# A change to a kernel

A Trainium2 kernel in raw Bass. Each change is traced through the code before it is run; then its result is given, and at the end why.

## The inputs

From the reference program:

~~~python
D_MODEL = 1024
BATCH = 1
SEQ = 2048
DEPTH = 2
DEC_BATCH = 8
DEC_SEQ = 1
PAST_LEN = 16384
PAGE_SIZE = 128
MIX_WIDTH = D_MODEL
GLA_WIDTH = MIX_WIDTH // 2
RET_WIDTH = MIX_WIDTH - GLA_WIDTH
GLA_HEADS = 4
GLA_DV = GLA_WIDTH // GLA_HEADS
GLA_DK = GLA_DV // 2
GLA_RANK = 16
GLA_GATE_TAU = 16.0
RET_HEADS = 4
RET_DV = RET_WIDTH // RET_HEADS
RET_DK = RET_DV // 2
IN_COLS = (2 * GLA_HEADS * GLA_DK + 2 * GLA_WIDTH + GLA_RANK
           + 2 * RET_HEADS * RET_DK + 2 * RET_WIDTH)
CHUNK = 64
ROPE_BASE = 10000.0
EPS = 1e-6
GN_EPS = 1e-5
kernel_name = 'hymba_gla_retnet_hybrid_step'
F32 = jnp.float32
_drawn_inputs = setup_inputs
def setup_inputs(seed: int = 0) -> dict:
    key = jax.random.key(seed)
    ks = jax.random.split(key, 14)
    nrm = jax.random.normal
    return {
        'x_prompt': nrm(ks[0], (BATCH, SEQ, D_MODEL), F32),
        'x_sample': nrm(ks[1], (DEC_BATCH, DEC_SEQ, D_MODEL), F32),
        'state_gla': nrm(ks[2], (DEPTH, DEC_BATCH, GLA_HEADS, GLA_DK, GLA_DV), F32),
        'state_ret': nrm(ks[3], (DEPTH, DEC_BATCH, RET_HEADS, RET_DK, RET_DV), F32),
        'norm_w': 1.0 + 0.05 * nrm(ks[4], (DEPTH, D_MODEL), F32),
        'w_in': nrm(ks[5], (DEPTH, D_MODEL, IN_COLS), F32) * D_MODEL ** -0.5,
        'gla_w2': nrm(ks[6], (DEPTH, GLA_RANK, GLA_HEADS * GLA_DK), F32) * GLA_RANK ** -0.5,
        'gla_b': 0.1 * nrm(ks[7], (DEPTH, GLA_HEADS * GLA_DK), F32),
        'gla_norm_w': 1.0 + 0.05 * nrm(ks[8], (DEPTH, GLA_DV), F32),
        'ret_norm_w': 1.0 + 0.05 * nrm(ks[9], (DEPTH, RET_WIDTH), F32),
        'ret_norm_b': 0.02 * nrm(ks[10], (DEPTH, RET_WIDTH), F32),
        'w_out': nrm(ks[11], (DEPTH, MIX_WIDTH, D_MODEL), F32) * MIX_WIDTH ** -0.5,
        'final_norm_w': 1.0 + 0.05 * nrm(ks[12], (D_MODEL,), F32),
    }
def setup_inputs(seed=0):
    import zlib
    import numpy as np
    out = dict(_drawn_inputs(seed))
    spreads = {}
    factors = {'ret_norm_b': 5.104}
    for name, (base, spread) in spreads.items():
        noise = np.random.default_rng([zlib.crc32(name.encode()), seed]).standard_normal(out[name].shape)
        drawn = base * np.exp(spread * noise) if base else spread * noise
        out[name] = __import__('jax').numpy.asarray(drawn.astype(out[name].dtype))
    for name, factor in factors.items():
        out[name] = (out[name] * factor).astype(out[name].dtype)
    return out
~~~

## The kernel

This version passes the check below. Parts that the changes do not touch are left out, as marked.

~~~python
import itertools
from contextlib import ExitStack
import numpy as np
import concourse.bass as bass
from concourse import mybir
D, SEQ, DEPTH, DECB, PAST = 1024, 2048, 2, 8, 16384
HEADS, DK, DV, RANK = 4, 64, 128, 16
EPS, GN_EPS, TAU, ROPE_BASE = 1e-6, 1e-5, 16.0, 10000.0
TOK = 128
BLK = 512
TPB = BLK // TOK
NBLK = SEQ // BLK
# ... lines 13 to 26 left out
    def __init__(self, sem, per, base=0):
        self.sem, self.per, self.base = sem, per, base
    def at(self, n, k):
        return n * self.per + (self.base + k)
def build(nc, d):
# ... lines 32 to 34 left out
    with ctx:
# ... lines 36 to 50 left out
        y_t = region[:, 0:4096].rearrange("p (t n) -> p t n", t=TPB)
        g_t = region[:, 4096:6144].rearrange("p (h n) -> p h n", h=HEADS)
        o_n = region[:, 6144:8192].rearrange("p (t n) -> p t n", t=TPB)
        yn = region[:, 4096:8192].rearrange("p (t n) -> p t n", t=TPB)
        k_t = region[:, 8192:9216].rearrange("p (i n) -> p i n", i=2)
        rope = sb("rope", [128, 2, BLK])
        ex = sb("ex", [128, 2, 2, BLK])
# ... lines 58 to 81 left out
        yrs = sb("yrs", [128, TPB])
# ... lines 83 to 127 left out
        x_in, nw_in, rope_in, res_in, fin_in = (
            Count(sem(n), k, base) for n, k, base in (("x_in", 64, -64), ("nw_in", 16, 0), ("rope_in", 16, 0), ("res_in", 64, 0), ("fin_in", 16, 0)))
        x_first = [sem(f"x_first{t}") for t in range(TPB)]
        stored = Count(sem("stored"), 64, base=16)
        state_in, state_out, st_saved = sem("state_in"), sem("state_out"), sem("st_saved")
        proj = Count(sem("proj"), 24)
        gate_x, cum_b = Count(sem("gate_x"), 2), Count(sem("cum_b"), 2)
# ... lines 135 to 137 left out
        lr_sb, gate_l, ex_sb, em_sb, ex_one = Count(sem("lr_sb"), 1), Count(sem("gate_l"), 6), Count(sem("ex_sb"), 4), Count(sem("em_sb"), 2), Count(sem("ex_one"), 2)
# ... lines 139 to 144 left out
        mix_sb, y_add, hlo_sb = Count(sem("mix_sb"), 8), Count(sem("y_add"), 8, base=8), Count(sem("hlo_sb"), 8)
        xstat, xn_sb, ystat, yn_sb = Count(sem("xstat"), 4), Count(sem("xn_sb"), 1), Count(sem("ystat"), 4), Count(sem("yn_sb"), 2)
        rstd_o, rstd_x, rstd_y, mlo_sb = Count(sem("rstd_o"), 8), Count(sem("rstd_x"), 1), Count(sem("rstd_y"), 1), Count(sem("mlo_sb"), 8)
        ya_sb, yw_sb = Count(sem("ya_sb"), 2), Count(sem("yw_sb"), 4)
# ... lines 149 to 162 left out
        def load_half(act, n, h):
            act.wait_ge(lo_done, n * 2 * SLOTS + (h + 1))
            cols = GATE // 2 if gate(h) else 512
            layer = min((n + h // (2 * SLOTS)) // NBLK, DEPTH - 1)
            row = layer * SLOTS + h // 2 % SLOTS
            act.dma_start(w_stage[:, h % RING, 0:cols], d["w_slots"][row, :, 512 * (h % 2):512 * (h % 2) + cols]).then_inc(w_loaded[h % RING], 16)
        def split_hi(act, n, h):
# ... lines 170 to 172 left out
            if gate(h):
                src = w_stage[:, h % RING, 0:GATE // 2].rearrange("p (k n) -> p k n", n=RANK)
                nc.scalar.activation(w_gate[:, h % 2 * 4:h % 2 * 4 + 4, 0:RANK], src, ACT.Copy).then_inc(hi_done, 1)
            else:
                c = slice(512 * (h % 2), 512 * (h % 2) + 512)
                nc.scalar.activation(w_hi[:, h // 2 % RING, c], w_stage[:, h % RING, :], ACT.Copy).then_inc(hi_done, 1)
# ... lines 179 to 189 left out
        def blocks(l, body):
            for b in range(NBLK):
                body(l, l * NBLK + b, min(b, 2))
# ... lines 193 to 197 left out
        def tile_stats(vec, buf, t, halves=(0, 1)):
# ... lines 199 to 211 left out
        def next_stats(vec, m, first=False):
# ... lines 213 to 225 left out
        def next_hi(act, m, k):
# ... lines 227 to 230 left out
            nc.scalar.activation(h4, (X if k % 2 == 0 else ATT)[:, :].rearrange("p (t n) -> p t n", t=TPB), ACT.Copy, scale=nw[:, k:k + 1]).then_inc(h_sb.sem, 1)
            act.wait_ge(h_sb.sem, h_sb.at(m, k + 1))
            nc.scalar.activation(h_hi[:, k, :].rearrange("p (t n) -> p t n", t=TPB), h4, ACT.Copy).then_inc(hhi_sb.sem, 1)
# ... lines 234 to 248 left out
        def _(sp):
            def window(n, w):
                sp.wait_ge(slot_used, n * SLOTS + (w + RING))
            def load_next(m, t):
                src = d["x_prompt"] if m < NBLK or m == DEPTH * NBLK else d["acts"]
                if src is d["acts"]:
                    sp.wait_ge(stored.sem, stored.at(m - NBLK + 1, 0))
                c = m % NBLK * BLK + t * TOK
# ... lines 257 to 259 left out
            def store_out(n, t):
                l, b = n // NBLK, n % NBLK
                rows = slice(b * BLK + t * TOK, b * BLK + t * TOK + TOK)
                if l < DEPTH - 1:
                    sp.wait_ge(y_add.sem, y_add.at(n, 4 + t + 1))
                    sp.dma_start(d["acts"][rows, :], y_t[:, t, :]).then_inc(stored.sem, 16)
                else:
                    if t < 2:
                        sp.wait_ge(yn_sb.sem, yn_sb.at(b, t + 1))
                    else:
                        sp.wait_ge(yw_sb.sem, yw_sb.at(b, 2 * t - 2))
                    sp.dma_start(d["y_prompt"][rows, :], yn[:, t, :]).then_inc(stored.sem, 16)
# ... lines 272 to 297 left out
            for n in range(DEPTH * NBLK):
                l, b = n // NBLK, n % NBLK
# ... lines 300 to 302 left out
                for w in range(20):
# ... lines 304 to 314 left out
                    if b == 1:
                        if w == 8:
                            sp.wait_ge(stored.sem, stored.at(n, 0))
# ... lines 318 to 332 left out
                if b == NBLK - 1 and l < DEPTH - 1:
                    sp.wait_ge(gate_x.sem, gate_x.at(n, 2))
                    sp.wait_ge(s_v.sem, s_v.at(l, V_LAST))
                    load_par(l + 1)
                sp.wait_ge(st_ps.sem, st_ps.at(n, 8))
                src = d["x_prompt"] if l == 0 else d["acts"]
                if b == 1:
                    sp.wait_ge(s_v.sem, s_v.at(l, V_SS[1]))
                for t in range(TPB):
                    window(n, 25 + t)
                    sp.dma_start(y_t[:, t, :], src[b * BLK + t * TOK:b * BLK + t * TOK + TOK, :]).then_inc(res_in.sem, 16)
                if b == 0:
                    save_v(l, 1)
                sp.wait_ge(sgla_sb.sem, sgla_sb.at(n, 9))
                if l == DEPTH - 1:
                    sp.dma_start(fin_w, d["fin_w"]).then_inc(fin_in.sem, 16)
                if b == NBLK - 1:
                    sp.wait_ge(sret_sb.sem, sret_sb.at(n, 4))
                    sp.dma_start(d["ret_p"][l, :, :], s_ret[:, :]).then_inc(st_saved, 16)
                    sp.wait_ge(sgla_sb.sem, sgla_sb.at(n, 9))
                    sp.dma_start(d["gla_p"][l, :, :], s_gla[:, :]).then_inc(st_saved, 16)
                if n == (DEPTH - 1) * NBLK + 2:
                    sp.wait_ge(s_v.sem, s_v.at(l, V_LAST))
                    sp.wait_ge(state_out, l * 64 + 64)
                    sp.dma_start(d["y_sample"], ys).then_inc(fin_out, 16)
            for t in range(TPB):
                store_out(DEPTH * NBLK - 1, t)
            sp.wait_ge(x_in.sem, x_in.at(DEPTH * NBLK, 64))
            sp.wait_ge(nw_in.sem, nw_in.at(DEPTH * NBLK, 16))
            sp.wait_ge(fin_out, 16)
            sp.wait_ge(st_saved, 16 * 2 * DEPTH + 32)
            sp.wait_ge(state_out, 16 * 4 * DEPTH)
            sp.wait_ge(stored.sem, stored.at(DEPTH * NBLK, 0))
        @block.gpsimd
        def _(pool):
            pool.memset(half[:, :], -0.5).then_inc(sets, 1)
            pool.memset(spare[:, 31:32], 0.0).then_inc(sets, 1)
            pool.memset(z_u[:, 0:64], 0.0).then_inc(sets, 1)
            pool.memset(lr_s[:, :], 1.0).then_inc(sets, 1)
            pool.memset(a_gla[:, :, :], 0.0).then_inc(sets, 1)
            for c, (s, credit) in enumerate(((lo_done, RING), (slot_used, RING), (stored.sem, 16), (y_add.sem, 8), (st_saved, 32))):
                pool.memset(tmp[:, 0, c:c + 1], 0.0).then_inc(s, credit)
            pool.wait_ge(sets, 5)
            def rsqrt(dst, src, s):
                pool.tensor_tensor(dst, src, half[0:dst.shape[0], 0:dst.shape[-1]], ALU.pow).then_inc(s, 1)
            def final_weight(n, i):
                b, t, c = n % NBLK, 2 + i // 2, slice(512 * (i % 2), 512 * (i % 2) + 512)
                pool.wait_ge(ya_sb.sem, ya_sb.at(b, i // 2 + 1))
                pool.wait_ge(fin_in.sem, fin_in.at(b, 16))
                pool.tensor_tensor(yn[:, t, c], yn[:, t, c], fin_w[:, c], ALU.mult).then_inc(yw_sb.sem, 1)
            pool.wait_ge(xstat.sem, xstat.at(0, 4))
            rsqrt(xrs[:, :], xvar[:, :], rstd_x.sem)
            pool.wait_ge(s_v.sem, s_v.at(0, 4 - 6))
            rsqrt(srs[:, :], svar[:, :], s_p.sem)
            for h in range(2 * AHEAD):
                split_lo(pool, 0, h)
            for l in range(DEPTH):
                def body(l, n, kind):
# ... lines 391 to 398 stand in the diff
                        for g, first in ((0, 10), (1, 22)):
                            t = w - first
                            if 0 <= t < TPB:
                                pool.wait_ge(ostat.sem, ostat.at(n, 3 * (t + 1) if g == 0 else 12 + 4 * (t + 1)))
                                rsqrt(rstd[:, t % 2, :], var[:, t % 2, :], rstd_o.sem)
                        if w == 19:
                            pool.wait_ge(xstat.sem, xstat.at(n + 1, 4))
                            rsqrt(xrs[:, :], xvar[:, :], rstd_x.sem)
                        if w in (19, 20, 21) and kind == 1:
                            pool.wait_ge(s_v.sem, s_v.at(l, V_VAR))
                            c = slice(22 * (w - 19), min(22 * (w - 19) + 22, 64))
                            rsqrt(rs_s[:, c], v_s[:, 0, c], s_p.sem)
                        if 15 <= w < 19:
                                t = w - 15
                                g = 4
                                pool.wait_ge(mhi_sb.sem, mhi_sb.at(n, t + 1))
                                pool.tensor_tensor(m_lo[:, g:g + 4, TOK * t:TOK * t + TOK], tmp[:, t % 2, :].rearrange("p (h n) -> p h n", h=4),
                                                   m_hi[:, g:g + 4, TOK * t:TOK * t + TOK].bitcast(f32), ALU.subtract).then_inc(mlo_sb.sem, 1)
                    if l == DEPTH - 1:
                        pool.wait_ge(ystat.sem, ystat.at(n % NBLK, 4))
                        rsqrt(yrs[:, :], xvar[:, :], rstd_y.sem)
                blocks(l, body)
            for i in range(4):
                final_weight(DEPTH * NBLK - 1, i)
        @block.tensor
        def _(pe):
            pe.wait_ge(const_in, 160)
            for k in range(KT):
                next_transpose(pe, 0, k)
            for l in range(DEPTH):
                def body(l, n, kind):
                    def hT_slot0():
                        pe.wait_ge(hlo_sb.sem, hlo_sb.at(n, 8))
                        if n == 0:
                            sample_transposed(l)
                        if kind == 0:
                            pe.wait_ge(par_in, l * 48 + 48)
                        wait_slot(pe, n, 0)
                        for k in range(KT):
                            r = slice(32 * (k % 4), 32 * (k % 4) + 32)
                            i = pe.matmul(ATT[r, :].rearrange("p (t n) -> p t n", t=TPB), wg[:, k, :], xn[:, :, 128 * k:128 * k + 128], start=(k < 4), stop=(k >= 4))
                        if kind == 0:
                            pe.wait_ge(s_v.sem, s_v.at(l, V_H))
                            for k in range(KT):
                                i = pe.matmul(X[0:16, 256:288], hs[:, k, :], w_gate[:, k, :], start=(k == 0), stop=(k == KT - 1))
                        i.then_inc(slot_used, 1)
                    def sample_transposed(l):
                        pe.wait_ge(s_v.sem, s_v.at(l, 0))
                        for k in range(KT):
                            i = pe.matmul(ST[:, 8 * k:8 * k + 8], xsn[:, 128 * k:128 * k + 128], ident[0:8, 0:8], start=True, stop=True)
                        i.then_inc(xs_t.sem, 1)
                    def unit_slot(u, s):
                        j = 1 + 4 * u + s
                        wait_slot(pe, n, j)
                        r = j % RING
# ... lines 454 to 495 left out
                    def free_sample_bank(u):
                        if u == 1:
                            pe.wait_ge(z_sb.sem, z_sb.at(l, 2))
                        elif u == 2:
                            pe.wait_ge(kn_sb.sem, kn_sb.at(n, 2))
                        elif u == 3:
                            pe.wait_ge(sret_sb.sem, sret_sb.at(n, 4))
                        elif u == 4:
                            pe.wait_ge(z_sb.sem, z_sb.at(l, 5))
                        elif u == 5:
# ... lines 506 to 560 left out
                    def free_bank(u, q):
                        if u == 0:
                            pe.wait_ge(y_add.sem, n * 8 + (4 + q + 1))
                        elif u == 1:
                            pe.wait_ge(q_raw.sem, q_raw.at(n, q + 1)) if q < 2 else pe.wait_ge(k_raw.sem, k_raw.at(n, q - 1))
                        elif u == 2:
                            pe.wait_ge(v_sb.sem, v_sb.at(n, q + 1))
                        elif u == 3:
                            pe.wait_ge(g_silu.sem, g_silu.at(n, q + 1))
                        elif u == 4:
                            pe.wait_ge(qk_gla.sem, qk_gla.at(n, q + 1))
                        elif u == 5:
                            pe.wait_ge(v_sb.sem, v_sb.at(n, 4 + q + 1))
                        elif u == 6:
                            pe.wait_ge(g_silu.sem, g_silu.at(n, 4 + q + 1))
                        else:
                            pe.wait_ge(y_add.sem, y_add.at(n, q + 1))
# ... lines 578 to 640 left out
                    def mixed_t(g, t):
# ... lines 642 to 649 left out
                        elif t < 2:
# ... lines 651 to 655 left out
                            pe.wait_ge(mix_sb.sem, mix_sb.at(n, 4 + t - 1))
                        for h in range(HEADS):
                            i = pe.transpose(dst[:, 128 * h:128 * h + 128], o_n[:, t, 128 * h:128 * h + 128], ident[:, :])
                        i.then_inc(mt_ps.sem, 1)
                    hT_slot0()
                    sample_work(0)
                    for w in range(1, SLOTS):
                        u, s = (w - 1) // 4, (w - 1) % 4
                        if u == 6 and s == 0:
                            pe.wait_ge(mlo_sb.sem, mlo_sb.at(n, 4))
                        unit_slot(u, s)
                        if w == 1:
                            for hf, dst in ((0, ATT), (1, OB)):
                                if hf == 0:
                                    pe.wait_ge(lr_sb.sem, lr_sb.at(n, 1))
                                elif kind == 2:
                                    pe.wait_ge(s_v.sem, s_v.at(l, V_X1))
                                for t2 in range(2):
                                    t = 2 * hf + t2
                                    i = pe.matmul(dst[:, 256 * t2:256 * t2 + 256], lr_t[:, TOK * t:TOK * t + TOK], w2b[:, :], start=True, stop=True)
                                i.then_inc(gate_x.sem, 1)
                        if w == 4:
                            for p, dst in ((0, ATT), (1, OB)):
                                pe.wait_ge(la_sb.sem, la_sb.at(n, 2))
                                for t in range(TPB):
                                    i = pe.matmul(dst[:, TOK * t:TOK * t + TOK], la[:, t, 128 * p:128 * p + 128], cum[:, :], start=True, stop=True)
                                i.then_inc(cum_b.sem, 1)
                        if w in (7, 19):
                            keys_natural(w // 19)
                        for g, first in ((0, 8), (1, 20)):
                            t = w - first
                            if 1 <= t <= TPB:
                                outputs(g, t - 1)
                            if 0 <= t < TPB:
                                scores(g, t)
                            if 1 <= t <= TPB:
                                state_update(g, t - 1)
                        if 13 <= w < 17:
                            mixed_t(0, w - 13)
                        if w in (25, 26):
                            mixed_t(1, 2 * (w - 25))
                            mixed_t(1, 2 * (w - 25) + 1)
                        if 27 <= w < 31:
                            for k in (2 * (w - 27), 2 * (w - 27) + 1):
                                if k == 0:
                                    pe.wait_ge(mix_sb.sem, mix_sb.at(n, 7))
                                if k == 1:
                                    pe.wait_ge(att_sb.sem, att_sb.at(n, 8))
                                    if kind == 0:
                                        pe.wait_ge(vn_sb.sem, vn_sb.at(l, 2))
                                next_transpose(pe, n + 1, k)
                        if w == 31 and n % NBLK == NBLK - 1 and l < DEPTH - 1:
                            pe.wait_ge(mix_sb.sem, mix_sb.at(n, 8))
                            sample_transposed(l + 1)
                        sample_work(w)
# ... lines 711 to 716 stand in the diff
            for h in range(2 * AHEAD):
                split_hi(act, 0, h)
                load_half(act, 0, h + 2)
            for k in range(KT):
                next_hi(act, 0, k)
            for l in range(DEPTH):
                def body(l, n, kind):
                    def z_out(w):
                        u = Z_READ.index(w)
                        if u in (2, 3, 5):
                            act.wait_ge(zt_ps.sem, zt_ps.at(l, {2: 2, 3: 3, 5: 4}[u]))
                        elif u == 0:
                            act.wait_ge(zt_ps.sem, zt_ps.at(l, 1))
                        elif u == 4:
                            act.wait_ge(v_out, l * 32 + 16)
                        act.wait_ge(slot_used, n * SLOTS + (w + RING))
                        dst = z_v if u in (1, 4) else z_u
                        nc.scalar.activation(dst, (ST if Z_BANK[u] == "S" else X)[0:16, :], ACT.Copy).then_inc(z_sb.sem, 1)
                    def sample_work(w):
                        if kind == 1 or kind == 2:
                            return
                        if w == 1:
                            act.wait_ge(slot_used, n * SLOTS + (1 + RING))
                            nc.scalar.activation(z_u[:, 0:64].rearrange("p (a n) -> p a n", a=2)[:, :, 0:RANK], X[0:16, 256:288].rearrange("p (a n) -> p a n", a=2), ACT.Copy).then_inc(z_sb.sem, 1)
                        if w == 2:
                            act.wait_ge(zt_ps.sem, zt_ps.at(l, 1))
                            nc.scalar.activation(lr_s[0:RANK, :], X[0:RANK, 128:136], ACT.Copy)
                            nc.scalar.activation(lr_s[32:32 + RANK, :], X[32:32 + RANK, 128:136], ACT.Copy).then_inc(zt_sb.sem, 1)
                        if w == 3:
                            act.wait_ge(gx_ps.sem, gx_ps.at(l, 1))
                            nc.scalar.activation(gt[:, :], X[:, 144:160], ACT.Abs).then_inc(gl_s.sem, 1)
                            act.wait_ge(gl_s.sem, gl_s.at(l, 1))
                            nc.scalar.activation(gt[:, :], gt[:, :], ACT.Exp, scale=-1.0).then_inc(gl_s.sem, 1)
                            act.wait_ge(gl_s.sem, gl_s.at(l, 2))
                            nc.scalar.activation(gt[:, :], gt[:, :], ACT.Ln, bias=1.0).then_inc(gl_s.sem, 1)
                        if w in (15, 27):
                            act.wait_ge(vn_ps.sem, vn_ps.at(l, 1 + w // 27))
                            nc.scalar.activation(z_v[0:8, :], ATT[0:8, :], ACT.Copy).then_inc(vn_sb.sem, 1)
                        if w in (7, 14, 18, 26):
                            c = (7, 14, 18, 26).index(w)
                            act.wait_ge(zt_ps.sem, zt_ps.at(l, c + 2))
                            nc.scalar.activation(z_t[:, 4 * c:4 * c + 4, :], (X[:, 128:160] if c == 0 else ATT[:, 0:32]).rearrange("p (a b) -> p a b", b=8),
                                                 ACT.Copy).then_inc(zt_sb.sem, 1)
                        if w == 7:
                            act.wait_ge(s_v.sem, s_v.at(l, V_LA))
                            nc.scalar.activation(al[:, :], al[:, :], ACT.Exp, scale=1.0 / TAU).then_inc(al_s.sem, 1)
                        if w == 27:
                            act.wait_ge(zt_sb.sem, zt_sb.at(l, 5))
                            for g in range(2):
                                nc.scalar.activation(sg_s[:, 32 * g:32 * g + 32].rearrange("p (a b) -> p a b", b=8), z_t[:, 4 + 8 * g:8 + 8 * g, :],
                                                     ACT.Tanh, scale=0.5).then_inc(tg_s.sem, 1)
                    for w in range(SLOTS):
                        if w == 1:
                            act.wait_ge(slot_used, n * SLOTS + (1 + RING))
                            act.wait_ge(const_in, 160)
# ... lines 772 to 783 stand in the diff
                        if w in (13, 25):
                            g = w // 25
                            if g == 1:
                                act.wait_ge(mix_sb.sem, mix_sb.at(n, 4))
                            for q in range(4):
                                wait_bank(act, n, 2 + 3 * g, q)
                                nc.scalar.activation(g_t[:, q, :], P[q][:, :], ACT.Tanh, scale=0.5).then_inc(g_tanh.sem, 1)
                        if kind == 0 and w in Z_READ:
                            z_out(w)
                        for h in (2 * (w + AHEAD), 2 * (w + AHEAD) + 1):
# ... lines 794 to 799 stand in the diff
                                nc.scalar.activation(tmp[:, hf, :], src[:, :], ACT.Abs).then_inc(gate_l.sem, 1)
                                act.wait_ge(gate_l.sem, gate_l.at(n, 3 * hf + 1))
                                nc.scalar.activation(tmp[:, hf, :], tmp[:, hf, :], ACT.Exp, scale=-1.0).then_inc(gate_l.sem, 1)
                                act.wait_ge(gate_l.sem, gate_l.at(n, 3 * hf + 2))
                                nc.scalar.activation(tmp[:, hf, :], tmp[:, hf, :], ACT.Ln, bias=1.0).then_inc(gate_l.sem, 1)
                        if w == 6:
                            for p, src in ((0, ATT), (1, OB)):
                                act.wait_ge(cum_b.sem, cum_b.at(n, p + 1))
                                for sgn in range(2):
                                    nc.scalar.activation(ex[:, p, sgn, :], src[:, :], ACT.Exp, scale=1.0 - 2.0 * sgn).then_inc(ex_sb.sem, 1)
                                nc.scalar.activation(em[:, :, p, 0], src[:, MID:BLK:TOK], ACT.Exp).then_inc(em_sb.sem, 1)
                            for p in range(2):
                                act.wait_ge(ex_sb.sem, ex_sb.at(n, 2 * p + 2))
                                nc.scalar.activation(ex[:, p, :, MID:BLK:TOK], half[:, 0:2 * TPB].rearrange("p (a b) -> p a b", a=2), ACT.Exp, scale=0.0).then_inc(ex_one.sem, 1)
# ... lines 814 to 819 stand in the diff
                                o4 = o_n[:, t, :].rearrange("p (i h n) -> p i h n", i=2, h=2)
                                for hh in range(2):
                                    i = nc.scalar.activation(o4[:, :, hh, :], OUT[hh].rearrange("p (i n) -> p i n", i=2), ACT.Copy)
                                i.then_inc(o_sb.sem, 1)
                        if 14 <= w < 18:
                            t = w - 14
                            act.wait_ge(mt_ps.sem, mt_ps.at(n, t + 1))
                            if t >= 2:
                                act.wait_ge(mlo_sb.sem, mlo_sb.at(n, t - 1))
                            for h in range(HEADS):
                                i = nc.scalar.activation(tmp[:, t % 2, 128 * h:128 * h + 128], X[:, 128 * h:128 * h + 128], ACT.Identity,
                                                         scale=parh[:, 1 + h:2 + h], bias=parh[:, 5 + h:6 + h])
                            i.then_inc(m_aff.sem, 1)
                        if 15 <= w < 19:
                            t = w - 15
                            act.wait_ge(mix_sb.sem, mix_sb.at(n, t + 1))
                            nc.scalar.activation(m_hi[:, 4:8, TOK * t:TOK * t + TOK], tmp[:, t % 2, :].rearrange("p (h n) -> p h n", h=4), ACT.Copy).then_inc(mhi_sb.sem, 1)
# ... lines 837 to 848 stand in the diff
        def _(vec):
            next_stats(vec, 0, first=True)
            vec.wait_ge(const_in, 160)
            vec.wait_ge(sets, 5)
            def step(i):
                i.then_inc(s_v.sem, 1)
            def sample_stats(l, k):
                for s in range(2):
                    i = vec.bn_stats(sbn[:, 6 * s:6 * s + 6], xs[:, 512 * s:512 * s + 512])
                step(i)
                vec.wait_ge(s_v.sem, s_v.at(l, k + 1))
                apart()
                step(vec.bn_aggr(sagg[:, :], sbn[:, :]))
                vec.wait_ge(s_v.sem, s_v.at(l, k + 2))
                step(vec.tensor_tensor(smsq[:, :], sagg[:, 0:1], sagg[:, 0:1], ALU.mult))
                vec.wait_ge(s_v.sem, s_v.at(l, k + 3))
                step(vec.scalar_tensor_tensor(svar[:, :], smsq[:, :], EPS, sagg[:, 1:2], ALU.add, ALU.add))
            def sample_norm(l, first):
                if first:
                    vec.wait_ge(s_p.sem, s_p.at(l, 0))
                    step(vec.tensor_scalar(xsn[:, :], xs[:, :], srs[:, :], None, ALU.mult))
                    step(vec.memset(spare[:, 30:31], 0.0))
                else:
                    vec.wait_ge(s_p.sem, s_p.at(l, 4))
                    vec.wait_ge(v_out, l * 32 + 32)
                    vec.wait_ge(state_out, l * 64 + 64)
                    step(vec.tensor_scalar(xsn[:, :], xs[:, :], srs[:, :], None, ALU.mult))
                    if l < DEPTH - 1:
                        step(vec.memset(spare[:, 30:31], 0.0))
                        return
                    vec.wait_ge(fin_in.sem, fin_in.at(2, 16))
                    step(vec.scalar_tensor_tensor(ys[:, :], xs[:, :], srs[:, :], fin_w[0:8, :], ALU.mult, ALU.mult))
            vec.tensor_scalar(gmask[:, :], rmask[:, 0:TOK], 0.0, None, ALU.is_gt)
            vec.tensor_copy(ms[:, :, 8:32], spare[:, 31:32].unsqueeze(2).to_broadcast([128, KT, 24]))
            sample_stats(0, -6)
            next_norm(vec, 0)
            sample_norm(0, True)
            for k in range(KT):
                next_lo(vec, 0, k)
            for l in range(DEPTH):
                def body(l, n, kind):
                    def done(k):
                        vec.wait_ge(s_v.sem, s_v.at(l, k))
                    def sample_start(l):
                        vec.wait_ge(par_in, l * 48 + 48)
                        vec.wait_ge(xs_t.sem, xs_t.at(l, 1))
                        hs_v = hs_f[:, :].rearrange("p (k b) -> p k b", b=8)
                        step(vec.tensor_tensor(hs_v, ST[:, 0:64].rearrange("p (k b) -> p k b", b=8),
                                               par[:, 0:8].unsqueeze(2).to_broadcast([128, 8, 8]), ALU.mult))
                        vec.wait_ge(s_v.sem, s_v.at(l, 1))
                        step(vec.tensor_copy(hs[:, :, 0:8], hs_v))
                        vec.wait_ge(s_v.sem, s_v.at(l, 2))
                        step(vec.tensor_tensor(hs[:, :, 8:16], hs_v, hs[:, :, 0:8].bitcast(f32), ALU.subtract))
                        vec.tensor_scalar(parh[:, :], par[:, 8:17], 0.5, None, ALU.mult)
                    def clear_states():
                        vec.wait_ge(st_saved, l * 32 + 32)
# ... lines 905 to 1002 left out
                    def sample_work(w):
# ... lines 1004 to 1028 left out
                        if n % NBLK == 2 and w == 8:
# ... lines 1030 to 1069 left out
                                i = vec.tensor_scalar(s_mid[:, c], s_gla[:, c], cc[:, p, t:t + 1], None, ALU.mult)
                            else:
                                i = vec.tensor_scalar(s_gla[:, c], s_gla[:, c], ex[:, p, 0, BLK - 1:BLK], None, ALU.mult)
                        i.then_inc(sgla_sb.sem, 1)
                    def stats(g, t):
                        z, base = t % 2, 3 * t if g == 0 else 12 + 4 * t
                        vec.wait_ge(o_sb.sem, o_sb.at(n, 4 * g + t + 1))
                        for h in range(HEADS):
                            i = vec.bn_stats(bns[:, z, h, :], o_n[:, t, 128 * h:128 * h + 128])
                        i.then_inc(ostat.sem, 1)
                        vec.wait_ge(ostat.sem, ostat.at(n, base + 1))
                        apart()
                        for h in range(HEADS):
                            i = vec.bn_aggr(agg[:, z, h, :], bns[:, z, h, :])
                        i.then_inc(ostat.sem, 1)
                        vec.wait_ge(ostat.sem, ostat.at(n, base + 2))
                        if g == 0:
                            vec.tensor_scalar(var[:, z, :], agg[:, z, :, 1], GN_EPS, None, ALU.add).then_inc(ostat.sem, 1)
                        else:
                            vec.tensor_tensor(msq[:, z, :], agg[:, z, :, 0], agg[:, z, :, 0], ALU.mult).then_inc(ostat.sem, 1)
                            vec.wait_ge(ostat.sem, ostat.at(n, base + 3))
                            vec.scalar_tensor_tensor(var[:, z, :], msq[:, z, :], EPS, agg[:, z, :, 1], ALU.add, ALU.add).then_inc(ostat.sem, 1)
                    def norm(g, t):
                        z = t % 2
                        vec.wait_ge(rstd_o.sem, rstd_o.at(n, 4 * g + t + 1))
                        for h in range(HEADS):
                            oh = o_n[:, t, 128 * h:128 * h + 128]
                            if g == 0:
                                i = vec.tensor_scalar(oh, oh, agg[:, z, h, 0:1], rstd[:, z, h:h + 1], ALU.subtract, ALU.mult)
                            else:
                                i = vec.tensor_scalar(oh, oh, rstd[:, z, h:h + 1], None, ALU.mult)
                        i.then_inc(normed.sem, 1)
                    def silu(g):
                        for q in range(4):
                            vec.wait_ge(g_tanh.sem, g_tanh.at(n, 4 * g + q + 1))
                            vec.scalar_tensor_tensor(g_t[:, q, :], g_t[:, q, :], 1.0, P[q][:, :], ALU.add, ALU.mult).then_inc(g_silu.sem, 1)
                    def mixed(g, t):
                        gate = g_t[:, :, TOK * t:TOK * t + TOK]
                        dst = tmp[:, t % 2, :].rearrange("p (h n) -> p h n", h=HEADS)
                        if g == 0:
                            vec.wait_ge(m_aff.sem, m_aff.at(n, t + 1))
                            if t == 0:
                                vec.wait_ge(g_silu.sem, g_silu.at(n, 4))
                            vec.tensor_tensor(dst, dst, gate, ALU.mult).then_inc(mix_sb.sem, 1)
                        else:
                            vec.wait_ge(mt_ps.sem, mt_ps.at(n, 4 + t + 1))
                            if t == 0:
                                vec.wait_ge(g_silu.sem, g_silu.at(n, 8))
                            vec.wait_ge(mlo_sb.sem, mlo_sb.at(n, 4 + t - 1 if t >= 2 else 4))
                            src = (X if t % 2 == 0 else ST)[:, :].rearrange("p (h n) -> p h n", h=HEADS)
                            vec.scalar_tensor_tensor(dst, src, parh[:, 0:1], gate, ALU.mult, ALU.mult).then_inc(mix_sb.sem, 1)
                            tile = slice(TOK * t, TOK * t + TOK)
                            vec.wait_ge(mix_sb.sem, mix_sb.at(n, 4 + t + 1))
                            vec.tensor_copy(m_hi[:, 0:4, tile], dst).then_inc(mhi_sb.sem, 1)
                            vec.wait_ge(mhi_sb.sem, mhi_sb.at(n, 4 + t + 1))
                            vec.tensor_tensor(m_lo[:, 0:4, tile], dst, m_hi[:, 0:4, tile].bitcast(f32), ALU.subtract).then_inc(mlo_sb.sem, 1)
# ... lines 1126 to 1133 stand in the diff
                        vec.wait_ge(la_sb.sem, la_sb.at(n, 2))
                        c = 0
                        for i_ in (2, 3, 0, 1):
                            buf = q_t[:, i_, :] if i_ < 2 else k_t[:, i_ - 2, :]
                            if i_ < 2:
                                vec.wait_ge(q_raw.sem, q_raw.at(n, i_ + 1))
                            else:
                                vec.wait_ge(k_raw.sem, k_raw.at(n, i_ - 1))
                            if c > 0:
                                vec.wait_ge(rope_st.sem, rope_st.at(n, c))
                            apart()
                            vec.stream_shuffle(r_tmp[:, :], buf, [(p + 16) % 32 for p in range(32)]).then_inc(rope_st.sem, 1)
                            vec.wait_ge(rope_st.sem, rope_st.at(n, c + 1))
                            vec.tensor_tensor(buf, buf, rope[:, 0, :], ALU.mult).then_inc(rope_st.sem, 1)
                            vec.wait_ge(rope_st.sem, rope_st.at(n, c + 2))
                            vec.tensor_tensor(r_tmp[:, :], r_tmp[:, :], rope[:, 1, :], ALU.mult).then_inc(rope_st.sem, 1)
                            vec.wait_ge(rope_st.sem, rope_st.at(n, c + 3))
                            vec.tensor_tensor(buf, buf, r_tmp[:, :], ALU.add).then_inc(rope_st.sem, 1)
                            c += 4
                    if n == 0:
                        sample_start(l)
                    for w in range(1, SLOTS):
                        if kind == 0 and w == 2:
                            clear_states()
                        if w in (3, 4):
                            hf = w - 3
                            vec.wait_ge(gate_l.sem, gate_l.at(n, 3 * hf + 3))
                            vec.scalar_tensor_tensor(la[:, 2 * hf:2 * hf + 2, :].rearrange("p a n -> p (a n)"), (ATT, OB)[hf][:, :], 0.0, tmp[:, hf, :],
                                                     ALU.min, ALU.subtract).then_inc(la_sb.sem, 1)
                        if w == 5:
                            rotate()
                        if w == 8:
                            vec.wait_ge(ex_one.sem, ex_one.at(n, 2))
                            vec.wait_ge(em_sb.sem, em_sb.at(n, 2))
                            for p in range(2):
                                i = vec.tensor_tensor(cc[:, p, 0:TPB - 1], ex[:, p, 0, TOK - 1:BLK - TOK:TOK], em[:, 1:TPB, p, 0], ALU.mult)
                            i.then_inc(cc_sb.sem, 1)
                            for p in range(2):
                                c = slice(128 * p, 128 * p + 128)
                                i = vec.tensor_scalar(s_mid[:, c], s_gla[:, c], em[:, 0, p, 0:1], None, ALU.mult)
                            i.then_inc(sgla_sb.sem, 1)
                        if w == 13:
                            silu(0)
                        if w == 17:
                            for p in range(2):
                                wait_bank(vec, n, 3, p)
                                vec.scalar_tensor_tensor(q_t[:, p, :], P[p][:, :], DK ** -0.5, ex[:, p, 0, :], ALU.mult, ALU.mult).then_inc(qk_gla.sem, 1)
                            for p in range(2):
                                wait_bank(vec, n, 3, 2 + p)
                                vec.tensor_tensor(k_t[:, p, :], P[2 + p][:, :], ex[:, p, 1, :], ALU.mult).then_inc(qk_gla.sem, 1)
                        if w == 25:
                            silu(1)
                        if w in (8, 20):
                            keys(w // 20)
                        if w == 20 and kind == 1:
                            sample_variance()
# ... lines 1190 to 1210 left out
                        if w == 29:
                            for q in range(4):
                                vec.wait_ge(res_in.sem, res_in.at(n, 64))
                                wait_bank(vec, n, 6, q)
                                vec.tensor_tensor(y_t[:, q, 0:512], P[q][:, :], y_t[:, q, 0:512], ALU.add).then_inc(y_add.sem, 1)
# ... lines 1216 to 1218 left out
                        if w == 30 and l == DEPTH - 1:
                            vec.wait_ge(y_add.sem, y_add.at(n, 4))
                            for t in range(TPB):
                                tile_stats(vec, y_t, t, (0,))
                        sample_work(w)
                    if n % NBLK == NBLK - 1 and l < DEPTH - 1:
                        sample_start(l + 1)
                    for q in range(4):
                        wait_bank(vec, n, 7, q)
                        vec.tensor_tensor(y_t[:, q, 512:1024], P[q][:, :], y_t[:, q, 512:1024], ALU.add).then_inc(y_add.sem, 1)
                        if q > 0 and l == DEPTH - 1:
                            vec.wait_ge(y_add.sem, y_add.at(n, 4 + q))
                            tile_stats(vec, y_t, q - 1, (1,))
                    if kind == 1:
                        sample_residual(1)
                    if l == DEPTH - 1:
                        vec.wait_ge(y_add.sem, y_add.at(n, 8))
                        tile_stats(vec, y_t, TPB - 1, (1,)).then_inc(ystat.sem, 1)
                        mean_square(vec, ystat, n % NBLK)
                        vec.wait_ge(rstd_y.sem, rstd_y.at(n % NBLK, 1))
                        vec.wait_ge(fin_in.sem, fin_in.at(n % NBLK, 16))
                        for t in range(2):
                            vec.scalar_tensor_tensor(yn[:, t, :], y_t[:, t, :], yrs[:, t:t + 1], fin_w[:, :], ALU.mult, ALU.mult).then_inc(yn_sb.sem, 1)
                    if n % NBLK == 2:
                        sample_norm(l, False)
                blocks(l, body)
def rotary_tables():
# ... lines 1246 to 1257 left out
    out = np.stack([tab.reshape(128, NBLK, BLK).transpose(1, 0, 2) for tab in (cos, sin)], axis=2).astype(np.float32)
# ... lines 1259 to 1267 left out
def kernel(x_prompt, x_sample, state_gla, state_ret, norm_w, w_in, gla_w2, gla_b,
# ... lines 1269 to 1295 left out
    nw_all = np.stack([par[min(m // NBLK, DEPTH - 1), :, 0:8] for m in range(DEPTH * NBLK + 1)])
# ... lines 1297 to 1347 left out
~~~

## The check

Each version is built for the chip and then run in the instruction-level simulator with its race detector on. The run must end, and the outputs must be finite and agree with the reference within bounds. A version can fail by a data race, a semaphore race, a deadlock, NaN or inf, wrong values, a read of memory that it has not written, or a refusal by the build. The simulator fills memory that was never written with NaN and refuses most reads of bytes that still belong to an earlier tile. The race detector takes semaphore waits and drains, with what follows from them, as order. Queue order serves between TensorE's matmuls and transposes, except in the row-tile case below; on another engine it does not order a compute instruction's write after an earlier compute instruction's read, whatever the distance. It also counts as data races, when nothing orders them, two engines on one PSUM bank and 32-partition quadrant, reads included; two matmuls from different row tiles of one tiling mode into one bank and quadrant; and two Pool instructions in which different Q7 cores both read or both write the same 16 partitions, the cores being counted from each operand's start partition. A wait on an engine's compute instruction covers its earlier compute instructions. Most reads of SBUF or PSUM bytes last written under another tensor's name are refused, padding included.

## Change 1, to the kernel above

~~~diff
--- before.py
+++ after.py
@@ -391,8 +391,8 @@
                     for w in range(SLOTS):
                         split_lo(pool, n, 2 * (w + AHEAD))
                         split_lo(pool, n, 2 * (w + AHEAD) + 1)
-                        if w < 4 and n > NBLK * (DEPTH - 1):
-                            final_weight(n - 1, w)
+                        if 4 <= w < 8 and n > NBLK * (DEPTH - 1):
+                            final_weight(n - 1, w - 4)
                         if w == 9 and n % NBLK == 2:
                             pool.wait_ge(s_v.sem, s_v.at(l, V_NV))
                             rsqrt(srs[:, :], svar[:, :], s_p.sem)
@@ -711,6 +711,11 @@
                 blocks(l, body)
         @block.scalar
         def _(act):
+            def final_scale(n):
+                act.wait_ge(y_add.sem, y_add.at(n, 8))
+                act.wait_ge(rstd_y.sem, rstd_y.at(n % NBLK, 1))
+                for t in (2, 3):
+                    nc.scalar.activation(yn[:, t, :], y_t[:, t, :], ACT.Copy, scale=yrs[:, t:t + 1]).then_inc(ya_sb.sem, 1)
             act.wait_ge(sets, 5)
             load_half(act, 0, 0)
             load_half(act, 0, 1)
@@ -772,12 +777,12 @@
                             nc.scalar.activation(lr_t, ATT[:, :], ACT.Identity, bias=bias_row[:, :]).then_inc(lr_sb.sem, 1)
                         if w == 5:
                             for q in range(2):
-                                if q == 0:
-                                    act.wait_ge(stored.sem, stored.at(n, 0))
                                 wait_bank(act, n, 0, 2 + q)
                                 nc.scalar.activation(k_t[:, q, :], P[2 + q][:, :], ACT.Copy).then_inc(k_raw.sem, 1)
                         if w in (9, 21):
                             g = w // 21
+                            if g == 0 and n <= NBLK * (DEPTH - 1):
+                                act.wait_ge(stored.sem, stored.at(n, 0))
                             for q in range(4):
                                 wait_bank(act, n, 1 + 3 * g, q)
                                 nc.scalar.activation(v_n[:, q, :], P[q][:, :], ACT.Copy).then_inc(v_sb.sem, 1)
@@ -794,6 +799,8 @@
                             split_hi(act, n, h)
                             load_half(act, n, h + 2)
                         sample_work(w)
+                        if w == 3 and n > NBLK * (DEPTH - 1):
+                            final_scale(n - 1)
                         if w == 2:
                             for hf, src in ((0, ATT), (1, OB)):
                                 act.wait_ge(gate_x.sem, gate_x.at(n, hf + 1))
@@ -814,6 +821,8 @@
                         for g, first in ((0, 10), (1, 22)):
                             t = w - first
                             if 0 <= t < TPB:
+                                if g == 0 and t == 0 and n > NBLK * (DEPTH - 1):
+                                    act.wait_ge(stored.sem, stored.at(n, 0))
                                 act.wait_ge(o_ps.sem, o_ps.at(n, 4 * g + t + 1))
                                 if t < TPB - 1:
                                     act.wait_ge(att_sb.sem, att_sb.at(n, 4 * g + t + 2))
@@ -837,12 +846,8 @@
                         if 28 <= w < 32:
                             next_hi(act, n + 1, 2 * (w - 28))
                             next_hi(act, n + 1, 2 * (w - 28) + 1)
-                    if l == DEPTH - 1:
-                        act.wait_ge(y_add.sem, y_add.at(n, 8))
-                        act.wait_ge(rstd_y.sem, rstd_y.at(n % NBLK, 1))
-                        for t in (2, 3):
-                            nc.scalar.activation(yn[:, t, :], y_t[:, t, :], ACT.Copy, scale=yrs[:, t:t + 1]).then_inc(ya_sb.sem, 1)
                 blocks(l, body)
+            final_scale(DEPTH * NBLK - 1)
             for h in (2 * (SLOTS + AHEAD), 2 * (SLOTS + AHEAD) + 1):
                 act.wait_ge(w_loaded[h % RING], (DEPTH * NBLK - 1) * (2 * SLOTS // RING * 16) + (h // RING + 1) * 16)
         @block.vector
@@ -1126,8 +1131,10 @@
                     def rotate():
                         for p in range(2):
                             wait_bank(vec, n, 0, p)
-                            if p == 0:
+                            if p == 0 and n <= NBLK * (DEPTH - 1):
                                 vec.wait_ge(stored.sem, stored.at(n, 0))
+                            elif p == 0:
+                                vec.wait_ge(yn_sb.sem, yn_sb.at((n - 1) % NBLK, 2))
                             q4 = [a.rearrange("p (t n) -> p t n", t=TPB) for a in (q_t[:, p, :], P[p][:, :])]
                             vec.tensor_tensor(q4[0], q4[1], qdec[:, p, :].unsqueeze(1).to_broadcast([128, TPB, TOK]), ALU.mult).then_inc(q_raw.sem, 1)
                         vec.wait_ge(rope_in.sem, rope_in.at(n, 16))
~~~

### Trace

1. Hunks in order.
 - Pool: `final_weight(n - 1, w)` at w 0–3 becomes `final_weight(n - 1, w - 4)` at w 4–7. Touches `yn[:, 2:4]`, ya_sb, yw_sb.
 - ACT: new helper `final_scale(n)`. Reads `y_t[:, 2:4]` and yrs, writes `yn[:, 2:4]`; y_add, rstd_y, ya_sb.
 - ACT w 5: the `stored` wait before the `k_t` copy goes.
 - ACT w 9: a `stored` wait before `v_n`, only for n <= 4.
 - ACT w 3: `final_scale(n - 1)` for n > 4.
 - ACT w 10: a `stored` wait before the first `o_n` write, for n > 4.
 - ACT end of body: the old scale block goes; `final_scale(7)` follows the blocks.
 - Vector rotate: for n > 4 the `stored` wait becomes `yn_sb.at((n - 1) % NBLK, 2)`.

2. Layout. `y_t` is region 0:4096 with 1024 columns per tile. `g_t` is 4096:6144, the bytes of `yn[:, 0:2]`. `o_n` is 6144:8192, the bytes of `yn[:, 2:4]`. `k_t` is 8192:9216, outside both. The definitions of `q_t`, `v_n` and the natural keys are left out. The residual load into `y_t` waits for `st_ps.at(n, 8)`, so operands of scores and state updates plausibly live in 0:4096; their exact places are unseen.

3. Counts of the moved work. With NBLK 4 and DEPTH 2 the threshold is n > 4. Block 5 runs `final_scale(4)`, block 6 runs 5, block 7 runs 6, and `final_scale(7)` follows the loop. Each gives ya_sb two increments. Pool runs i = 0..3 with `ya_sb.at(b, i // 2 + 1)`: for b = 0 that is 1, 1, 2, 2, and yw_sb reaches 4. Tail `final_weight(7, i)` waits for 7, 7, 8, 8, and ACT's tail supplies 8. No trip is missing or doubled. The activation keeps its operands and its `scale=yrs[:, t:t + 1]`, a [128,1] pointer, which the Trainium skill's ScalarE page lists as a legal scale operand.

4. Does `final_scale` at w 3 read settled data? `y_add.at(n, 8)` covers both halves of the Vector adds of block n-1. `rstd_y.at` follows Pool's power at the end of body n-1. `y_t` is reloaded only after `st_ps.at(n, 8)` in block n, long after w 3. yrs is rewritten by Pool at the end of body n, after Pool itself waited for ya_sb 2 at w 6. So neither input can be overwritten under the read.

5. May ACT write `yn[:, 2:4]` at w 3? Its previous tenant is `o_n` of block n-1, read by PE transposes at slots 25 and 26. The y_add wait follows unit 7 on PE, hence those transposes. The next `o_n` write is at w 10, now behind `stored.at(n, 0)` = 64n + 16. Since the counter starts with 16, this means all four stores of every earlier block. For n = 5 it is 336 = 16 + 5·64. Stores of tiles 2 and 3 wait for yw_sb 2 and 4, so Pool's multiplies are covered too.

6. Is `g_t` still protected? Stores of `yn[:, 0:2]` read it. ACT first writes it at w 13, after the stored wait at w 10 in the same stream. Vector's `silu` follows g_tanh. For n <= 4 the wait at w 9 is earlier still.

7. Removing the wait at w 5: does `k_t` need it? Columns 8192:9216 are stored by no `store_out`, and `wait_bank(act, n, 0, 2 + q)` remains. The wait's other duty, holding later writes into 0:4096, passes to w 9 for n <= 4, where stores read `y_t` directly (n = 4 waits for block 3). For n > 4 no store reads `y_t`; only Vector and `final_scale` do.

8. `v_n` at w 9 with n > 4: is it ordered after the Vector reads of `y_t`? Rotate waits for yn_sb 2, whose two increments cover `yn[:, 0]`, `yn[:, 1]` and the earlier statistics. Only then comes q_raw. PE's `free_bank` for u 1 waits for `q_raw.at(n, q + 1)`, and ACT waits for the unit 1 bank before the `v_n` copy. That chain reaches back to Vector.

9. `v_n` against ACT's own reads in `final_scale`: queue order does not serve for a write after a read. However k_raw at w 5 is a later ACT instruction than `final_scale`, and `free_bank` for u 1, q 2 and 3 waits for k_raw. A unit spans four slots, so the finishing matmul of bank 0 should follow those waits on PE's queue. The body of `unit_slot` is left out. With it in that form the wait on PE covers ACT's earlier reads.

10. `q_t` at Vector w 5 against `final_scale`'s reads of `y_t[:, 2:4]`. gate_l comes from ACT w 2, before `final_scale`. `wait_bank(vec, n, 0, p)` needs unit 0, whose weights were split before `final_scale`. So nothing printed orders the first `q_t` write after that read. It is a race if `q_t` lies in columns 2048:4096, and none if it lies in 0:2048, where only Vector reads and yn_sb 2 closes it. The definition is unseen. The choice of yn_sb 2, the counter of exactly tiles 0 and 1, fits the lower half but proves nothing.

11. Natural keys by Vector at w 8: rotate takes i_ = 2 first and waits for `k_raw.at(n, 1)`, an ACT instruction after `final_scale`. These writes are ordered wherever they lie.

12. Deadlock. ACT at w 3 of block 5 needs the ends of Vector and Pool bodies 4; neither needs ACT at block 5 w 3. Pool at w 4 runs its two `split_lo` before waiting for ya_sb, and ACT's loads for them are issued by w 3. Pool reaches w 7 needing PE ring slots of unit 1 at most, which need q_raw and k_raw, both now free of `stored`. PE slot 9 waits for v_sb, given at ACT w 9, also free of `stored` for n > 4. ACT then stops at w 10 for stores that need only Pool w 7 and SP.

13. SP's calls of `store_out` are left out, but at b 1, w 8 SP itself waits for `stored.at(n, 0)`, so in block 5 they are issued by then. Should rope loading sit behind a store, PE would stop at slot 7's `keys_natural`; slot 7's matmuls are already past by then. No cycle shows.

14. Semaphore order: stores of block n begin after yn_sb of n, which follows Vector `silu`, g_tanh and ACT's stored wait. So increments of the next block cannot meet this block's wait.

15. Weighing. Counts, stores and progress close. The riskiest access is `q_t` at w 5 for n > 4, closed by `yn_sb.at((n - 1) % NBLK, 2)` provided `q_t` sits in the first two `y_t` tiles. Otherwise a data race would be met first. The forecast is a pass, with that placement as the remaining doubt.

Verdict before the run: it passes the check (chance of passing: 79 in 100).

### Result

The version failed with a data race.

~~~text
RaceCondition: Single-core race (core 0)
WRITE(ex) without proper synchronization with prior op READ(ex) which is Pool instruction #438, but this WRITE is only synchronized with Pool instructions through #436.
Prior Instruction I-1299 :  PL TensorTensor wait:S[fin_in]>=16 out=[dt.float32@region_set+7168:[[9216, 128], [1, 512]]] in=[dt.float32@region_set+7168:[[9216, 128], [1, 512]], dt.float32@ex_set:[[2048, 128], [1, 512]]] op=AluOpType.mult  update:S[yw_sb]++1
Current Instruction I-14006 : ACT Activation wait:S[cum_b]>=11 out=[dt.float32@ex_set:[[2048, 128], [1, 512]]] in=[dt.float32@bank4_set:[[512, 128], [1, 512]], 0, 1, 0] func=ActivationFunctionType.Exp  update:S[ex_sb]++1
~~~

## Trying a fix

The current instruction is ACT's first `ex[:, 0, 0, :]` write at w 6 of n = 5, as `cum_b` 11 is 2·5 + 1. The prior one, Pool #438, writes `region_set+7168`, tile 3's lower half of `yn`: `final_weight(4, 2)`. It reads `fin_w`, which the message places in `ex`'s bytes. Hunk one moved it from w 2 to w 6, and no printed wait orders ACT behind it. ACT must wait for yw_sb 4 before its first `ex` write. That alone would likely deadlock: `final_weight(4, 3)` at Pool w 7 follows a `split_lo` which, its body being unseen, likely needs ACT's w 7 `split_hi`. The multiplies therefore move to w 3–6 as well, still behind `final_scale` through ya_sb.

~~~diff
--- before.py
+++ after.py
@@ -392,6 +392,6 @@
                         split_lo(pool, n, 2 * (w + AHEAD))
                         split_lo(pool, n, 2 * (w + AHEAD) + 1)
-                        if 4 <= w < 8 and n > NBLK * (DEPTH - 1):
-                            final_weight(n - 1, w - 4)
+                        if 3 <= w < 7 and n > NBLK * (DEPTH - 1):
+                            final_weight(n - 1, w - 3)
                         if w == 9 and n % NBLK == 2:
                             pool.wait_ge(s_v.sem, s_v.at(l, V_NV))
@@ -811,4 +811,6 @@
                                 nc.scalar.activation(tmp[:, hf, :], tmp[:, hf, :], ACT.Ln, bias=1.0).then_inc(gate_l.sem, 1)
                         if w == 6:
+                            if n > NBLK * (DEPTH - 1):
+                                act.wait_ge(yw_sb.sem, yw_sb.at((n - 1) % NBLK, 4))
                             for p, src in ((0, ATT), (1, OB)):
                                 act.wait_ge(cum_b.sem, cum_b.at(n, p + 1))
~~~

For n = 5, 6, 7 the wait asks for 4, 8, 12, exactly the multiplies of blocks 4 to n - 1, so every Pool read of `fin_w` precedes the `ex` write. The later `fin_w` load follows through sgla_sb. Pool's w 6 splits need ACT's w 6 splits, which precede the new wait, so no cycle is expected. The unseen ring waits and the unseen place of `q_t` against `final_scale`'s reads remain as the smaller risks. Chance of passing: 85 in 100.

The patched version passed the check.

The run confirms that the two hunks together remove the race and finish without deadlock; the patched version was not run on a chip. It cures the fault with a real order. What it gives up is any overlap of the last multiplies with the first `ex` writes. That the wait alone would deadlock was a guess at the left-out `split_lo` body, and no run tested either hunk alone. A wait for yw_sb 3 before sgn 0 and 4 before sgn 1 might also serve.

## Why change 1 failed

The rule is that a tenant of shared memory must be read out before the next tenant is written. In the passing kernel ACT met `stored.at(n, 0)` at w 5, before ex. For n = 5 that is 336, and tile 3's store waits for yw_sb 4. The Trainium skill's architecture page says engines run in parallel and meet only through semaphores, so a chip could scale part of `y_prompt` by exponentials (not run).

The trace in hindsight. Step 7 went wrong. It asked only whether `k_t` and "later writes into 0:4096" needed the wait at w 5, and did not list ACT's other writes between w 5 and w 10, such as `ex[:, p, sgn, :]` at w 6. Step 1 and step 3 also left `fin_w` and `fin_in` out of what `final_weight` touches, so its second operand was never asked about. Step 4 concluded too early that `y_t` could not be overwritten under the read: it looked only at the reload, although step 2 had placed other tenants in 0:4096 as plausible, and step 10 had to take up `q_t` again.

A printed clue was there: SP reloads the constant `fin_w` in every block of the last layer, only after `sgla_sb.at(n, 9)`, and readers wait for fin_in per block. A constant reloaded each time suggests shared memory, and the closing `s_gla` update behind sgla_sb reads `ex[:, p, 0, BLK - 1:BLK]`.

Step 15 therefore ranked the wrong access first. The `q_t` doubt of step 10 is not what the message names. The patched version keeps both the Vector wait for yn_sb 2 and `final_scale` at w 3, and it passed, so the check found no race there.

To carry over. When a semaphore wait is moved later on an engine, list every access of that engine between the old place and the new, every access of another engine that was ordered only through that engine's later signals, and every operand of the work the wait covered. Each one that shares bytes with such an operand, where either side writes, needs another order. A constant that is reloaded each block should be suspected of sharing its memory.
